# Row-wise cosine similarity of two 8192 × 8192 float32 matrices

A Trainium2 kernel in Tile, and a series of changes to it. Each change is traced through the code, then its result is given.

The first 60 row tiles are handled as 30 groups of two tiles each. SP loads x and y of a group alternately into three SBUF slots, TensorE turns each `landed` semaphore into `for_act` and `for_dve`, ACT squares and sums both halves of every slot, and DVE forms the x·y sums, holding the last 4096 columns of x in the PSUM tile `side`. These loops are ordered by hand-counted semaphores that `take` waits for and subtracts. The last four row tiles are loaded in the pieces listed in `PIECES`, where the `Queue` and `Ring` classes count marks per engine and emit the waits. Norms, the added `EPS` and reciprocals follow on ACT and DVE, TensorE transposes the results into rows, and two DMAs store them.

## The reference

~~~python
import numpy as np
def setup_inputs():
    return {
        "x": np.random.randn(8192, 8192).astype(np.float32),
        "y": np.random.randn(8192, 8192).astype(np.float32),
    }
def reference(x: np.ndarray, y: np.ndarray) -> np.ndarray:
    x_norm = np.linalg.norm(x, axis=1, keepdims=True)
    y_norm = np.linalg.norm(y, axis=1, keepdims=True)
    return np.sum(x * y, axis=1) / (x_norm.squeeze() * y_norm.squeeze() + 1e-8)
import numpy as _np_drawn
_drawn = setup_inputs
def setup_inputs():
    _np_drawn.random.seed(166764961)
    return _drawn()
~~~

## The kernel

This version passes the check below.

~~~python
from contextlib import ExitStack
import concourse.bass as bass
import concourse.tile as tile
from concourse import bass_utils, mybir
from concourse._compat import with_exitstack
FP32 = mybir.dt.float32
U8 = mybir.dt.uint8
ALU = mybir.AluOpType
ACTF = mybir.ActivationFunctionType
AX = mybir.AxisListType
EPS = 1e-8
XX, YY, XY = 0, 1, 2
def lead_with_first_load(nc):
    blocks = nc.m.functions[0].blocks
    body = next(b for b in blocks if any(i.opcode == "DMACopy" for i in b.instructions))
    load = next(i for i in body.instructions if i.opcode == "DMACopy")
    assert not load.sync_info.on_wait
    opening = blocks[0]
    head = list(opening.instructions)
    at = next(n for n, i in enumerate(head) if i.opcode == "Drain" and i.engine == load.engine)
    body.instructions = [i for i in body.instructions if i.name != load.name]
    opening.instructions = head[:at] + [load] + head[at:]
class Queue:
    def __init__(self, engine, sem):
        self.engine, self.sem, self.count, self.seen = engine, sem, 0, {}
    def wait(self, *marks):
        need = {}
        for sem, n in marks:
            if self.seen.get(id(sem), 0) < n:
                need[id(sem)] = (sem, max(n, need.get(id(sem), (sem, 0))[1]))
        for key, (sem, n) in need.items():
            self.engine.wait_ge(sem, n)
            self.seen[key] = n
    def done(self, ins):
        ins.then_inc(self.sem, 1)
        self.count += 1
        return self.sem, self.count
@with_exitstack
def kernel_body(
    ctx: ExitStack,
    tc: tile.TileContext,
    x: bass.AP,
    y: bass.AP,
    out: bass.AP,
):
    nc = tc.nc
    nc.at_finalize(lead_with_first_load)
    P = nc.NUM_PARTITIONS
    n_rows, K = x.shape
    nt = n_rows // P
    NB, SLOTS = 4, 3
    G = (nt - NB) // 2
    R = G // SLOTS
    SIDE, BANK, VJUNK = 4096, 512, 3072
    CUT = 2 * K - SIDE
    xg = x[0:G * 2 * P, :].rearrange("(r a p j) k -> r a p (j k)", a=SLOTS, p=P, j=2)
    yg = y[0:G * 2 * P, :].rearrange("(r a p j) k -> r a p (j k)", a=SLOTS, p=P, j=2)
    xv = x.rearrange("(t p) k -> t p k", p=P)
    yv = y.rearrange("(t p) k -> t p k", p=P)
    PIECES = [
        [("x", 8192, "A"), ("y", 8192, "A")],
        [("x", 8192, "A"), ("y", 8192, "A")],
        [("x", 8192, "A"), ("y", 4096, "A"), ("y", 4096, "A")],
        [("x", 4096, "A"), ("y", 3072, "A"), ("x", 2432, "A"), ("y", 1792, "A"),
         ("y", 1408, "A"), ("x", 1024, "A"), ("y", 640, "A"), ("y", 640, "A"),
         ("x", 640, "V"), ("y", 256, "A"), ("y", 384, "A")],
    ]
    sb = ctx.enter_context(tc.tile_pool(name="sb", bufs=1))
    ps = ctx.enter_context(tc.tile_pool(name="ps", bufs=1, space=bass.MemoryType.PSUM))
    slots = [sb.tile([P, 2 * K], FP32, name=f"slot{s}") for s in range(SLOTS)]
    side = ps.tile([P, SIDE], FP32, name="side")
    junk = sb.tile([P, K], U8, name="junk")
    vjunk = sb.tile([P, VJUNK], U8, name="vjunk")
    gsum = sb.tile([P, 3, R, 2 * SLOTS], FP32, name="gsum")
    gnorm = sb.tile([P, 2, 2 * G], FP32, name="gnorm")
    gden = sb.tile([P, 2 * G], FP32, name="gden")
    part = sb.tile([P, 1], FP32, name="part")
    bsum = sb.tile([P, 3, NB], FP32, name="bsum")
    bnorm = sb.tile([P, 2, NB], FP32, name="bnorm")
    bden = sb.tile([P, NB], FP32, name="bden")
    base = sb.tile([P, 3], FP32, name="base")
    fin = sb.tile([P, 1], FP32, name="fin")
    ident = sb.tile([P, P], FP32, name="ident")
    dummy = sb.tile([P, 1], FP32, name="dummy")
    orow = sb.tile([G, P, 2], FP32, name="orow")
    dots = sb.tile([NB, P], FP32, name="dots")
    orl = sb.tile([NB, P], FP32, name="orl")
    def sem(name):
        return tc.alloc_semaphore(name)
    landed = [sem(f"landed{s}") for s in range(SLOTS)]
    for_act, for_dve = sem("for_act"), sem("for_dve")
    squared, x_squared, y_squared, partial, x_used, y_used = (
        sem(n) for n in ("squared", "x_squared", "y_squared", "partial", "x_used", "y_used"))
    act, dve, pe, pool = (
        Queue(e, sem(n)) for e, n in (
            (nc.scalar, "act"), (nc.vector, "dve"), (nc.tensor, "pe"), (nc.gpsimd, "pool")))
    sp = Queue(nc.sync, None)
    def take(engine, s, n=1):
        engine.wait_ge(s, n).then_inc(s, -n)
    def square(src, acc, into=junk):
        return nc.scalar.activation(out=into, in_=src, func=ACTF.Square, accum_out=acc)
    def dot(a, b, acc, into, init=0.0):
        return nc.vector.tensor_tensor_reduce(
            out=into, in0=a, in1=b, scale=1.0, scalar=init, op0=ALU.mult, op1=ALU.add,
            accum_out=acc)
    def load(src, m):
        return nc.sync.dma_start(out=slots[m % SLOTS], in_=src).then_inc(landed[m % SLOTS], 16)
    class Piece:
        def __init__(self, b, n):
            self.which, self.w, self.engine = PIECES[b][n]
            before = [q for q in PIECES[b][:n] if q[0] == self.which]
            self.i, a = len(before), sum(q[1] for q in before)
            half = slots[b % SLOTS]
            xs, ys = half[:, a:a + self.w], half[:, K + a:K + a + self.w]
            self.x, self.src = xs, xs if self.which == "x" else ys
            self.dram = (xv if self.which == "x" else yv)[nt - NB + b, :, a:a + self.w]
            self.mark = (sem(f"piece{b}_{n}"), 16)
            self.over = []
    pieces = [[Piece(b, n) for n in range(len(PIECES[b]))] for b in range(NB)]
    with tc.tile_critical():
        load(xg[0, 0], 0)
        load(yg[0, 0], 1)
        load(xg[0, 1], 2)
        with nc.sync.Fori(0, R - 1) as r:
            for m in range(SLOTS, 3 * SLOTS):
                g, src = m // 2, (yg if m % 2 else xg)
                if (m - SLOTS) % 2:
                    take(nc.sync, y_squared)
                    take(nc.sync, y_used)
                else:
                    take(nc.sync, x_used)
                load(src[r + g // SLOTS, g % SLOTS], m)
        for m in range(2 * G - 3, 2 * G):
            if (m - SLOTS) % 2:
                take(nc.sync, y_squared)
                take(nc.sync, y_used)
            else:
                take(nc.sync, x_used)
            g, src = m // 2, (yg if m % 2 else xg)
            load(src[g // SLOTS, g % SLOTS], m)
        with nc.tensor.Fori(0, R):
            for m in range(2 * SLOTS):
                take(nc.tensor, landed[m % SLOTS], 16)
                nc.tensor.sem_inc(for_act, 1)
                nc.tensor.sem_inc(for_dve, 1)
        act.done(nc.scalar.memzero(dummy))
        act.wait((act.sem, 1))
        act.done(nc.scalar.sqrt(out=dummy, in_=dummy))
        with nc.scalar.Fori(0, R) as r:
            for m in range(2 * SLOTS):
                s, q, c = slots[m % SLOTS], (YY if m % 2 else XX), m // 2 * 2
                take(nc.scalar, for_act)
                for j in range(2):
                    square(s[:, j * K:(j + 1) * K], gsum[:, q, r, c + j:c + j + 1]).then_inc(
                        squared, 1)
                    take(nc.scalar, squared)
                nc.scalar.sem_inc(y_squared if m % 2 else x_squared, 1)
        with nc.vector.Fori(0, R) as r:
            for a in range(SLOTS):
                xt, yt, c = slots[2 * a % SLOTS], slots[(2 * a + 1) % SLOTS], 2 * a
                take(nc.vector, for_dve)
                nc.vector.tensor_copy(out=side, in_=xt[:, CUT:])
                take(nc.vector, for_dve)
                take(nc.vector, x_squared)
                dot(xt[:, K:CUT], yt[:, K:CUT], part, xt[:, K:CUT]).then_inc(partial, 1)
                dot(xt[:, 0:K], yt[:, 0:K], gsum[:, XY, r, c:c + 1], xt[:, 0:K]).then_inc(
                    x_used, 1)
                take(nc.vector, partial)
                dot(side, yt[:, CUT:], gsum[:, XY, r, c + 1:c + 2], side, part).then_inc(
                    partial, 1)
                take(nc.vector, partial)
                nc.vector.sem_inc(y_used, 1)
        pool.done(nc.gpsimd.memset(ident, 0.0))
        pool.wait((pool.sem, 1))
        identity = pool.done(nc.gpsimd.affine_select(
            out=ident, in_=ident, compare_op=ALU.not_equal, fill=1.0, base=0,
            pattern=[[-1, P]], channel_multiplier=1))
        class Ring:
            def __init__(self, tile_, queue):
                self.tile, self.queue, self.at, self.live = tile_, queue, 0, []
            def room(self, w):
                if self.at + w > self.tile.shape[-1]:
                    self.at = 0
                a, self.at = self.at, self.at + w
                old = [k for k in self.live if k[0] < a + w and k[1] > a]
                self.live = [k for k in self.live if k not in old] + [(a, a + w, None)]
                self.queue.wait(*[k[2] for k in old])
                return self.tile[:, a:a + w]
            def done(self, ins):
                a, b, _ = self.live.pop()
                mark = self.queue.done(ins)
                self.live.append((a, b, mark))
                return mark
        ring = {"A": Ring(junk, act), "V": Ring(vjunk, dve)}
        def reciprocal(norm, den, squared, dotted):
            dve.wait(squared, dotted)
            m = dve.done(nc.vector.tensor_mul(out=den, in0=norm[:, 0], in1=norm[:, 1]))
            dve.wait(m)
            m = dve.done(nc.vector.tensor_scalar_add(out=den, in0=den, scalar1=EPS))
            dve.wait(m)
            return dve.done(nc.vector.reciprocal(out=den, in_=den))
        def flat(t):
            return t.rearrange("p q r c -> p q (r c)")
        def take_slot(b):
            m = 2 * G - SLOTS + b
            if b < SLOTS:
                if m % 2:
                    take(nc.sync, y_squared)
                    take(nc.sync, y_used)
                else:
                    take(nc.sync, x_used)
            else:
                sp.wait(*freed[b - SLOTS])
        freed = {}
        stores = []
        last = NB - 1
        for b in range(NB):
            ny = sum(1 for q in pieces[b] if q.which == "y")
            nx = len(pieces[b]) - ny
            parts, m_zero = bsum[:, :, b:b + 1], None
            if ny > 1:
                m = max(nx, ny - 1 if b == last else ny)
                parts = sb.tile([P, 3, m], FP32, name=f"parts{b}")
                m_zero = dve.done(nc.vector.memzero(parts))
            take_slot(b)
            for p in pieces[b]:
                nc.sync.dma_start(out=p.src, in_=p.dram).then_inc(p.mark[0], 16)
            marks = []
            xmarks = []
            for n, p in enumerate(pieces[b]):
                chained = b == last and n == len(pieces[b]) - 1
                if not chained:
                    acc = parts[:, XX if p.which == "x" else YY, p.i:p.i + 1]
                    xy, init = parts[:, XY, p.i:p.i + 1], 0.0
                else:
                    dve.wait(*marks)
                    m_base = dve.done(nc.vector.tensor_reduce(
                        out=base, in_=parts, axis=AX.X, op=ALU.add))
                    acc, xy, init = fin, bsum[:, XY, b:b + 1], base[:, XY:XY + 1]
                zero = [m_zero] if m_zero else []
                if p.engine == "A":
                    act.wait(p.mark, *zero)
                    mk = ring["A"].done(square(p.src, acc, ring["A"].room(p.w)))
                else:
                    dve.wait(p.mark, *zero)
                    mk = ring["V"].done(dot(p.src, p.src, acc, ring["V"].room(p.w)))
                marks.append(mk)
                if p.which == "x":
                    xmarks.append((p.mark, mk))
                else:
                    over = p.w > VJUNK
                    dve.wait(p.mark, *zero, *[q[0] for q in xmarks],
                             *([q[1] for q in xmarks] if over else []),
                             *([m_base] if chained else []))
                    if over:
                        mk_dot = dve.done(dot(p.x, p.src, xy, p.x, init))
                    else:
                        mk_dot = ring["V"].done(
                            dot(p.x, p.src, xy, ring["V"].room(p.w), init))
                    marks.append(mk_dot)
                if chained:
                    m_fin, m_dot = mk, marks[-1]
                if b == last and n == 5:
                    act.wait(m_sum)
                    m_norm = act.done(nc.scalar.activation(
                        out=bnorm[:, :, 0:last], in_=bsum[:, 0:2, 0:last], func=ACTF.Sqrt))
                    m_den = reciprocal(bnorm[:, :, 0:last], bden[:, 0:last], m_norm, m_sum)
            if ny > 1 and b != last:
                dve.wait(*marks)
                m_sum = dve.done(nc.vector.tensor_reduce(
                    out=bsum[:, :, b:b + 1], in_=parts, axis=AX.X, op=ALU.add))
            freed[b] = marks
            if b == 0:
                act.wait(*[k for k in marks if k[0] is act.sem])
                m_norm = act.done(nc.scalar.activation(
                    out=gnorm, in_=flat(gsum)[:, 0:2], func=ACTF.Sqrt))
                m_g = reciprocal(gnorm, gden, m_norm, marks[-1])
                dve.wait(m_g)
                m_g = dve.done(nc.vector.tensor_mul(
                    out=gden, in0=flat(gsum)[:, XY], in1=gden))
                rows = []
                for j in range(2):
                    t = side[0:G, j * BANK:j * BANK + P]
                    pe.wait(identity, m_g)
                    mk = pe.done(nc.tensor.transpose(
                        out=t, in_=gden[:, j:2 * G:2], identity=ident))
                    dve.wait(mk)
                    rows.append(dve.done(nc.vector.tensor_copy(out=orow[:, :, j], in_=t)))
                stored = (sem("stored_groups"), 16)
            if b == 2:
                sp.wait(*rows)
                nc.sync.dma_start(
                    out=out[0:G * 2 * P].rearrange("(g q) -> g q", q=2 * P),
                    in_=orow.rearrange("g p j -> g (p j)")).then_inc(stored[0], 16)
        psl = [side[0:NB, j * BANK:j * BANK + P] for j in range(2, 4)]
        act.wait(m_base)
        m_xn = act.done(nc.scalar.activation(
            out=bnorm[:, 0, last:], in_=base[:, XX:XX + 1], func=ACTF.Sqrt))
        act.wait(m_fin)
        m_yn = act.done(nc.scalar.activation(
            out=bnorm[:, 1, last:], in_=fin, func=ACTF.Sqrt, bias=base[:, YY:YY + 1]))
        pe.wait(identity, m_dot)
        m_xy = pe.done(nc.tensor.transpose(out=psl[0], in_=bsum[:, XY, :], identity=ident))
        act.wait(m_xy)
        m_dots = act.done(nc.scalar.copy(out=dots, in_=psl[0]))
        dve.wait(m_xn, m_yn)
        mk = dve.done(nc.vector.tensor_scalar(
            out=bden[:, last:], in0=bnorm[:, 1, last:], scalar1=bnorm[:, 0, last:],
            scalar2=EPS, op0=ALU.mult, op1=ALU.add))
        dve.wait(mk)
        mk = dve.done(nc.vector.reciprocal(out=bden[:, last:], in_=bden[:, last:]))
        pe.wait(m_den, mk)
        mk = pe.done(nc.tensor.transpose(out=psl[1], in_=bden, identity=ident))
        dve.wait(mk, m_dots)
        mk = dve.done(nc.vector.tensor_mul(out=orl, in0=psl[1], in1=dots))
        sp.wait(mk)
        stored_last = (sem("stored_last"), 16)
        nc.sync.dma_start(
            out=out.rearrange("(t p) -> t p", p=P)[nt - NB:, :], in_=orl).then_inc(
                stored_last[0], 16)
        sp.wait(stored, stored_last)
_INS = ['x', 'y']
_OUTS = [((8192,), 'float32')]
def kernel(**inputs):
    import numpy as _np
    import concourse.bacc as _bacc
    import concourse.tile as _tile
    from concourse import mybir as _mybir
    from concourse.bass_utils import run_bass_kernel_spmd as _run
    nc = _bacc.Bacc("TRN2", target_bir_lowering=False, num_devices=1)
    arrays, args = {}, []
    for name in _INS:
        a = _np.ascontiguousarray(inputs[name])
        if a.dtype.kind in "iu":
            a = a.astype(_np.int64)
        arrays[f"in_{name}_dram"] = a
        args.append(nc.dram_tensor(f"in_{name}_dram", a.shape, _mybir.dt.from_np(a.dtype), kind="ExternalInput").ap())
    for i, (shape, dtype) in enumerate(_OUTS):
        dt = _mybir.dt.from_np(_np.dtype(dtype))
        args.append(nc.dram_tensor(f"out_{i}_dram", shape, dt, kind="ExternalOutput").ap())
    with _tile.TileContext(nc) as tc:
        kernel_body(tc, *args)
    r = _run(nc, [arrays], core_ids=[0])
    got = tuple(r.results[0][f"out_{i}_dram"] for i in range(len(_OUTS)))
    return got[0]
~~~

## The check

Each version is built for the chip and then run in the instruction-level simulator with its race detector on. The run must end, and the outputs must be finite and agree with the reference within bounds. A version can fail by a data race (a PSUM bank conflict among them), a semaphore race, a deadlock, NaN or inf, wrong values, a read of memory that it has not written, or a refusal by the build. The simulator fills memory that was never written with NaN and refuses most reads of bytes that still belong to an earlier tile. Tile gives a tile its slot at its first write; tiles of one tag take their slots in the order in which the code first writes them, while other ready work may be reordered; a deadlock over slots is found when the kernel is built.

## Change 1, to the kernel above

~~~diff
--- before.py
+++ after.py
@@ -191,6 +191,13 @@
                 mark = self.queue.done(ins)
                 self.live.append((a, b, mark))
                 return mark
+        manys = {}
+        for b in range(NB):
+            ny = sum(1 for q in pieces[b] if q.which == "y")
+            if ny > 1:
+                m = max(len(pieces[b]) - ny, ny - 1 if b == NB - 1 else ny)
+                parts = sb.tile([P, 3, m], FP32, name=f"parts{b}")
+                manys[b] = parts, pool.done(nc.gpsimd.memset(parts, 0.0))
         ring = {"A": Ring(junk, act), "V": Ring(vjunk, dve)}
         def reciprocal(norm, den, squared, dotted):
             dve.wait(squared, dotted)
~~~

The change adds a loop ahead of the rings that allocates a `parts{b}` tile for each batch with several y pieces, zeroes it on GpSimd and stores it in `manys`. Two things are to be checked: whether the main loop's own `parts{b}` tile can get its slot in the `bufs=1` pool `sb`, and whether its `memzero` is ordered against GpSimd's `memset` on any bytes they share.

`parts = sb.tile([P, 3, m], FP32, name=f"parts{b}")` now stands in two loops. By `PIECES`, `ny` is 1 for batches 0 and 1, 2 for batch 2 and 7 for batch 3, so each loop makes a `parts2` of `[128, 3, 2]` and a `parts3` of `[128, 3, 6]`. The name is the tag and `sb` has `bufs=1`: one slot per tag for two tiles.

Both tiles of a tag get their first write under the one `with tc.tile_critical():`, by `nc.gpsimd.memset(parts, 0.0)` and by `nc.vector.memzero(parts)`. The section is atomic for scheduling, so it needs both slots at once. The first tile returns its slot only after its accessor, the `memset` inside that same section, has run. The section waits for the slot and the slot waits for the section.

The `memzero` also has no wait on `pool.sem`; the marks stored in `manys` are never passed to `dve.wait`. On shared bytes the two engines' writes would be unordered, but slots are settled at build, before the race detector runs.

Verdict: it deadlocks.

Result: the version deadlocked.

~~~text
DeadlockException: Deadlock detected!
Tile parts2_276 (needed by I-400, InstNoOp from kernel.py::120) is waiting for a slot of tag 'parts2' (without tag= or offset=, a tile's tag is its name) of pool 'sb' (bufs=1); all of that tag's slots are held by parts2_228.
Tile parts3_304 (needed by I-400, InstNoOp from kernel.py::120) is waiting for a slot of tag 'parts3' (without tag= or offset=, a tile's tag is its name) of pool 'sb' (bufs=1); all of that tag's slots are held by parts3_230.
If the tiles on a line above must be live at the same time, raise bufs= for their tag or give some of them another tag.
  line 348, in kernel: with _tile.TileContext(nc) as tc:
~~~

## Change 2, to the kernel above

~~~diff
--- before.py
+++ after.py
@@ -260,7 +260,7 @@
                     marks.append(mk_dot)
                 if chained:
                     m_fin, m_dot = mk, marks[-1]
-                if b == last and n == 5:
+                if b == last and n == 4:
                     act.wait(m_sum)
                     m_norm = act.done(nc.scalar.activation(
                         out=bnorm[:, :, 0:last], in_=bsum[:, 0:2, 0:last], func=ACTF.Sqrt))
~~~

The change issues the `Sqrt` over `bsum[:, 0:2, 0:last]` and the `reciprocal` into `bden` after piece 4 of the last batch instead of piece 5. Two things are to be checked: whether `m_sum` covers every write to the `bsum` columns read there, and whether the waits ACT and DVE now meet earlier depend only on work that can finish without the pieces behind them.

`m_sum` marks the `tensor_reduce` into `bsum[:, :, b:b + 1]` for batch 2, which stands behind `dve.wait(*marks)`. Columns 0 and 1 of `XX` and `YY` are written by ACT's squares of batches 0 and 1, where `parts` is `bsum[:, :, b:b + 1]` itself. Batch 2's marks carry higher counts of `act.sem`, and a count of n needs n marked ACT instructions finished. The reduce therefore follows those squares, and `m_sum` covers all three columns of `bsum[:, 0:2, 0:last]`.

In batch 3 `memzero(parts)` is the next DVE mark after `m_sum`, and ACT waits for it as `zero` before piece 0. `act.wait(m_sum)` after piece 4 finds a higher count in `seen` and emits nothing. ACT has only the squares of pieces 0 to 4 of this batch ahead of the `Sqrt`. DVE waits for that `m_norm` in `reciprocal` with only this batch's `memzero` and the dots of pieces 1, 3 and 4 ahead. SP issues all eleven loads behind `freed[0]` and `rows`, both marks of batch 0. No work ahead of either wait needs piece 5, so both are met.

Verdict: it passes the check.

Result: the version passed the check.

## Change 3, to the kernel above

~~~diff
--- before.py
+++ after.py
@@ -150,11 +150,9 @@
             for m in range(2 * SLOTS):
                 s, q, c = slots[m % SLOTS], (YY if m % 2 else XX), m // 2 * 2
                 take(nc.scalar, for_act)
-                for j in range(2):
-                    square(s[:, j * K:(j + 1) * K], gsum[:, q, r, c + j:c + j + 1]).then_inc(
-                        squared, 1)
-                    take(nc.scalar, squared)
-                nc.scalar.sem_inc(y_squared if m % 2 else x_squared, 1)
+                square(s[:, 0:K], gsum[:, q, r, c:c + 1])
+                square(s[:, K:], gsum[:, q, r, c + 1:c + 2]).then_inc(
+                    y_squared if m % 2 else x_squared, 1)
         with nc.vector.Fori(0, R) as r:
             for a in range(SLOTS):
                 xt, yt, c = slots[2 * a % SLOTS], slots[(2 * a + 1) % SLOTS], 2 * a
~~~

The change drops the `squared` handshake in the ACT loop and attaches the `x_squared` or `y_squared` increment to the second of the two `square` calls. Two things are to be checked: whether consecutive `square` calls that write all of `junk` are ordered with each other, and whether the second one's increment also implies that the first has finished with its slot and `gsum`.

`square` writes `into=junk` by default, and `junk` is `[P, K]`, 8192 one-byte columns. Each of the two calls covers 8192 elements, so both write all of `junk`. The first call now has no `then_inc`, and no wait stands between it and the second. ACT's queue is strict FIFO, yet the Trainium skill's page "ScalarE: Activation LUTs" gives back-to-back ACTIVATEs an overlap of about 93 ns, so the second can start before the first has finished. At m = 0, in the first pass, the second write of `junk` is unordered against the first: a data race.

At the second place the counts balance, with one increment of `x_squared` or `y_squared` per slot and one `take` for it. What that increment says about the first call rests on queue order alone. The pair of `junk` writes is issued before any taker can pass, so it is met first.

`junk` is scratch that no instruction reads, and the sums go to separate columns of `gsum`, so the order of the two `junk` writes cannot change the result. The check's ordering rule is what breaks.

Verdict: it fails with a data race.

Result: the version failed with a data race.

~~~text
RaceCondition: Single-core race (core 0)
WRITE(junk_65) without proper synchronization with prior op WRITE(junk_65) which is Activation instruction #3, but this WRITE is only synchronized with Activation instructions through #1.
Prior Instruction I-149 : ACT Activation out=[dt.uint8@junk_65_set:[[8192, 128], [1, 8192]], dt.float32@gsum_67_set:R[Activation_tmp_451][[180, 128], [1, 1]]] in=[dt.float32@slot0_61_set:[[16384, 128], [1, 8192]], 0, 1, 0] func=ActivationFunctionType.Square 
Current Instruction I-150 : ACT Activation out=[dt.uint8@junk_65_set:[[8192, 128], [1, 8192]], dt.float32@gsum_67_set:R[Activation_tmp_457][[180, 128], [1, 1]]] in=[dt.float32@slot0_61_set+8192:[[16384, 128], [1, 8192]], 0, 1, 0] func=ActivationFunctionType.Square  update:S[x_squared]++1
~~~

## Change 4, to the kernel above

~~~diff
--- before.py
+++ after.py
@@ -175,23 +175,12 @@
         identity = pool.done(nc.gpsimd.affine_select(
             out=ident, in_=ident, compare_op=ALU.not_equal, fill=1.0, base=0,
             pattern=[[-1, P]], channel_multiplier=1))
-        class Ring:
-            def __init__(self, tile_, queue):
-                self.tile, self.queue, self.at, self.live = tile_, queue, 0, []
-            def room(self, w):
-                if self.at + w > self.tile.shape[-1]:
-                    self.at = 0
-                a, self.at = self.at, self.at + w
-                old = [k for k in self.live if k[0] < a + w and k[1] > a]
-                self.live = [k for k in self.live if k not in old] + [(a, a + w, None)]
-                self.queue.wait(*[k[2] for k in old])
-                return self.tile[:, a:a + w]
-            def done(self, ins):
-                a, b, _ = self.live.pop()
-                mark = self.queue.done(ins)
-                self.live.append((a, b, mark))
-                return mark
-        ring = {"A": Ring(junk, act), "V": Ring(vjunk, dve)}
+        ring = {"A": 0, "V": 0}
+        def room(engine, w):
+            tile_, size = (junk, K) if engine == "A" else (vjunk, VJUNK)
+            a = ring[engine] if ring[engine] + w <= size else 0
+            ring[engine] = a + w
+            return tile_[:, a:a + w]
         def reciprocal(norm, den, squared, dotted):
             dve.wait(squared, dotted)
             m = dve.done(nc.vector.tensor_mul(out=den, in0=norm[:, 0], in1=norm[:, 1]))
@@ -240,10 +229,10 @@
                 zero = [m_zero] if m_zero else []
                 if p.engine == "A":
                     act.wait(p.mark, *zero)
-                    mk = ring["A"].done(square(p.src, acc, ring["A"].room(p.w)))
+                    mk = act.done(square(p.src, acc, room("A", p.w)))
                 else:
                     dve.wait(p.mark, *zero)
-                    mk = ring["V"].done(dot(p.src, p.src, acc, ring["V"].room(p.w)))
+                    mk = dve.done(dot(p.src, p.src, acc, room("V", p.w)))
                 marks.append(mk)
                 if p.which == "x":
                     xmarks.append((p.mark, mk))
@@ -252,12 +241,8 @@
                     dve.wait(p.mark, *zero, *[q[0] for q in xmarks],
                              *([q[1] for q in xmarks] if over else []),
                              *([m_base] if chained else []))
-                    if over:
-                        mk_dot = dve.done(dot(p.x, p.src, xy, p.x, init))
-                    else:
-                        mk_dot = ring["V"].done(
-                            dot(p.x, p.src, xy, ring["V"].room(p.w), init))
-                    marks.append(mk_dot)
+                    marks.append(dve.done(
+                        dot(p.x, p.src, xy, p.x if over else room("V", p.w), init)))
                 if chained:
                     m_fin, m_dot = mk, marks[-1]
                 if b == last and n == 5:
~~~

The change replaces the `Ring` class with a `room` function that hands out columns of `junk` and `vjunk` without tracking or waiting on earlier users. Two things are to be checked: whether an ACT `square` that reuses columns of `junk` is ordered after the one that last wrote them, and whether a DVE `dot` that reuses columns of `vjunk` is ordered likewise.

`room("A", w)` hands out columns of `junk`, K = 8192 wide, and starts again at 0 when `ring[engine] + w` exceeds the size. In batch 0 both pieces are 8192 wide. The x square takes columns 0 to 8192 and sets `ring["A"]` to 8192; the y square wraps to 0 and takes the same columns. Between them stands `act.wait(p.mark, *zero)`, where `p.mark` is the y piece's load and `zero` is empty, since `m_zero` is None in batch 0. ACT waits for a DMA there and not for the x square's mark, so two writes of all of `junk` are unordered: a data race.

On DVE the dots of batches 0 to 2 are 8192 or 4096 wide, above `VJUNK` = 3072, and write `p.x` in place. In batch 3 the 3072-wide dot fills `vjunk`, and the 1792-wide dot wraps to 0 behind waits on loads and `m_zero` only. That second fault comes three batches later, so ACT's pair is met first.

Both buffers are scratch that is never read, so the order of these writes cannot change the results; the check's ordering rule is broken.

Verdict: it fails with a data race.

Result: the version failed with a data race.

~~~text
RaceCondition: Single-core race (core 0)
WRITE(junk_65) without proper synchronization with prior op WRITE(junk_65) which is Activation instruction #123, but this WRITE is only synchronized with Activation instructions through #122.
Prior Instruction I-233 : ACT Activation wait:S[piece0_0]>=16 out=[dt.uint8@junk_65_set:[[8192, 128], [1, 8192]], dt.float32@bsum_71_set:[[12, 128], [1, 1]]] in=[dt.float32@slot0_61_set:[[16384, 128], [1, 8192]], 0, 1, 0] func=ActivationFunctionType.Square  update:S[act]++1
Current Instruction I-235 : ACT Activation wait:S[piece0_1]>=16 out=[dt.uint8@junk_65_set:[[8192, 128], [1, 8192]], dt.float32@bsum_71_set+4:[[12, 128], [1, 1]]] in=[dt.float32@slot0_61_set+8192:[[16384, 128], [1, 8192]], 0, 1, 0] func=ActivationFunctionType.Square  update:S[act]++1
~~~

## Change 5, on top of change 2

This one passes the check and is taken as given; a later change starts from it.

~~~diff
--- before.py
+++ after.py
@@ -10,6 +10,7 @@
 AX = mybir.AxisListType
 EPS = 1e-8
 XX, YY, XY = 0, 1, 2
+DVE = mybir.EngineType.DVE
 def lead_with_first_load(nc):
     blocks = nc.m.functions[0].blocks
     body = next(b for b in blocks if any(i.opcode == "DMACopy" for i in b.instructions))
@@ -17,7 +18,8 @@
     assert not load.sync_info.on_wait
     opening = blocks[0]
     head = list(opening.instructions)
-    at = next(n for n, i in enumerate(head) if i.opcode == "Drain" and i.engine == load.engine)
+    at = 1 + next(n for n, i in enumerate(head)
+                  if i.opcode == "ISA" and i.engine == load.engine)
     body.instructions = [i for i in body.instructions if i.name != load.name]
     opening.instructions = head[:at] + [load] + head[at:]
 class Queue:
@@ -60,10 +62,11 @@
     PIECES = [
         [("x", 8192, "A"), ("y", 8192, "A")],
         [("x", 8192, "A"), ("y", 8192, "A")],
-        [("x", 8192, "A"), ("y", 4096, "A"), ("y", 4096, "A")],
-        [("x", 4096, "A"), ("y", 3072, "A"), ("x", 2432, "A"), ("y", 1792, "A"),
-         ("y", 1408, "A"), ("x", 1024, "A"), ("y", 640, "A"), ("y", 640, "A"),
-         ("x", 640, "V"), ("y", 256, "A"), ("y", 384, "A")],
+        [("x", 8192, "A"), ("y", 4736, "A"), ("y", 3456, "A")],
+        [("x", 3968, "A"), ("y", 3200, "A"), ("x", 2176, "A"), ("y", 640, "V"),
+         ("y", 1024, "A"), ("y", 1280, "A"), ("x", 896, "A"), ("y", 896, "A"),
+         ("x", 768, "A"), ("y", 384, "A"), ("y", 384, "A"), ("x", 384, "V"),
+         ("y", 384, "A")],
     ]
     sb = ctx.enter_context(tc.tile_pool(name="sb", bufs=1))
     ps = ctx.enter_context(tc.tile_pool(name="ps", bufs=1, space=bass.MemoryType.PSUM))
@@ -155,7 +158,7 @@
                         squared, 1)
                     take(nc.scalar, squared)
                 nc.scalar.sem_inc(y_squared if m % 2 else x_squared, 1)
-        with nc.vector.Fori(0, R) as r:
+        with nc.Fori(0, R, engines=(DVE,), head_slot={DVE: 80}) as r:
             for a in range(SLOTS):
                 xt, yt, c = slots[2 * a % SLOTS], slots[(2 * a + 1) % SLOTS], 2 * a
                 take(nc.vector, for_dve)
@@ -191,6 +194,13 @@
                 mark = self.queue.done(ins)
                 self.live.append((a, b, mark))
                 return mark
+        manys = {}
+        for b in range(NB):
+            ny = sum(1 for q in pieces[b] if q.which == "y")
+            if ny > 1:
+                m = max(len(pieces[b]) - ny, ny - 1 if b == NB - 1 else ny)
+                parts = sb.tile([P, 3, m], FP32, name=f"parts{b}")
+                manys[b] = parts, pool.done(nc.gpsimd.memset(parts, 0.0))
         ring = {"A": Ring(junk, act), "V": Ring(vjunk, dve)}
         def reciprocal(norm, den, squared, dotted):
             dve.wait(squared, dotted)
@@ -215,13 +225,9 @@
         stores = []
         last = NB - 1
         for b in range(NB):
-            ny = sum(1 for q in pieces[b] if q.which == "y")
-            nx = len(pieces[b]) - ny
             parts, m_zero = bsum[:, :, b:b + 1], None
-            if ny > 1:
-                m = max(nx, ny - 1 if b == last else ny)
-                parts = sb.tile([P, 3, m], FP32, name=f"parts{b}")
-                m_zero = dve.done(nc.vector.memzero(parts))
+            if b in manys:
+                parts, m_zero = manys[b]
             take_slot(b)
             for p in pieces[b]:
                 nc.sync.dma_start(out=p.src, in_=p.dram).then_inc(p.mark[0], 16)
@@ -265,7 +271,7 @@
                     m_norm = act.done(nc.scalar.activation(
                         out=bnorm[:, :, 0:last], in_=bsum[:, 0:2, 0:last], func=ACTF.Sqrt))
                     m_den = reciprocal(bnorm[:, :, 0:last], bden[:, 0:last], m_norm, m_sum)
-            if ny > 1 and b != last:
+            if b in manys and b != last:
                 dve.wait(*marks)
                 m_sum = dve.done(nc.vector.tensor_reduce(
                     out=bsum[:, :, b:b + 1], in_=parts, axis=AX.X, op=ALU.add))
~~~

## Change 6, on top of change 5

~~~diff
--- before.py
+++ after.py
@@ -10,8 +10,7 @@
 AX = mybir.AxisListType
 EPS = 1e-8
 XX, YY, XY = 0, 1, 2
-DVE = mybir.EngineType.DVE
-def lead_with_first_load(nc):
+def first_load_and_last_wait(nc):
     blocks = nc.m.functions[0].blocks
     body = next(b for b in blocks if any(i.opcode == "DMACopy" for i in b.instructions))
     load = next(i for i in body.instructions if i.opcode == "DMACopy")
@@ -22,6 +21,14 @@
                   if i.opcode == "ISA" and i.engine == load.engine)
     body.instructions = [i for i in body.instructions if i.name != load.name]
     opening.instructions = head[:at] + [load] + head[at:]
+    closing = blocks[-1]
+    for b in blocks:
+        waits = [i for i in b.instructions
+                 if i.sync_info and any(
+                     "stored" in (w.ant_name or "") for w in i.sync_info.on_wait)]
+        if waits:
+            b.instructions = [i for i in b.instructions if i.name not in {w.name for w in waits}]
+            closing.instructions = waits + list(closing.instructions)
 class Queue:
     def __init__(self, engine, sem):
         self.engine, self.sem, self.count, self.seen = engine, sem, 0, {}
@@ -46,7 +53,7 @@
     out: bass.AP,
 ):
     nc = tc.nc
-    nc.at_finalize(lead_with_first_load)
+    nc.at_finalize(first_load_and_last_wait)
     P = nc.NUM_PARTITIONS
     n_rows, K = x.shape
     nt = n_rows // P
@@ -92,8 +99,8 @@
         return tc.alloc_semaphore(name)
     landed = [sem(f"landed{s}") for s in range(SLOTS)]
     for_act, for_dve = sem("for_act"), sem("for_dve")
-    squared, x_squared, y_squared, partial, x_used, y_used = (
-        sem(n) for n in ("squared", "x_squared", "y_squared", "partial", "x_used", "y_used"))
+    squared, x_squared, y_squared, partial, used = (
+        sem(n) for n in ("squared", "x_squared", "y_squared", "partial", "used"))
     act, dve, pe, pool = (
         Queue(e, sem(n)) for e, n in (
             (nc.scalar, "act"), (nc.vector, "dve"), (nc.tensor, "pe"), (nc.gpsimd, "pool")))
@@ -108,6 +115,7 @@
             accum_out=acc)
     def load(src, m):
         return nc.sync.dma_start(out=slots[m % SLOTS], in_=src).then_inc(landed[m % SLOTS], 16)
+    again = [*landed, for_act, for_dve, squared, x_squared, y_squared, partial]
     class Piece:
         def __init__(self, b, n):
             self.which, self.w, self.engine = PIECES[b][n]
@@ -117,8 +125,7 @@
             xs, ys = half[:, a:a + self.w], half[:, K + a:K + a + self.w]
             self.x, self.src = xs, xs if self.which == "x" else ys
             self.dram = (xv if self.which == "x" else yv)[nt - NB + b, :, a:a + self.w]
-            self.mark = (sem(f"piece{b}_{n}"), 16)
-            self.over = []
+            self.mark = (again.pop() if again and b == NB - 1 else sem(f"piece{b}_{n}"), 16)
     pieces = [[Piece(b, n) for n in range(len(PIECES[b]))] for b in range(NB)]
     with tc.tile_critical():
         load(xg[0, 0], 0)
@@ -127,18 +134,10 @@
         with nc.sync.Fori(0, R - 1) as r:
             for m in range(SLOTS, 3 * SLOTS):
                 g, src = m // 2, (yg if m % 2 else xg)
-                if (m - SLOTS) % 2:
-                    take(nc.sync, y_squared)
-                    take(nc.sync, y_used)
-                else:
-                    take(nc.sync, x_used)
+                take(nc.sync, used)
                 load(src[r + g // SLOTS, g % SLOTS], m)
         for m in range(2 * G - 3, 2 * G):
-            if (m - SLOTS) % 2:
-                take(nc.sync, y_squared)
-                take(nc.sync, y_used)
-            else:
-                take(nc.sync, x_used)
+            sp.wait((used, m - 2 * G + SLOTS + 1))
             g, src = m // 2, (yg if m % 2 else xg)
             load(src[g // SLOTS, g % SLOTS], m)
         with nc.tensor.Fori(0, R):
@@ -146,9 +145,10 @@
                 take(nc.tensor, landed[m % SLOTS], 16)
                 nc.tensor.sem_inc(for_act, 1)
                 nc.tensor.sem_inc(for_dve, 1)
-        act.done(nc.scalar.memzero(dummy))
-        act.wait((act.sem, 1))
-        act.done(nc.scalar.sqrt(out=dummy, in_=dummy))
+        nc.scalar.memzero(dummy).then_inc(squared, 1)
+        take(nc.scalar, squared)
+        nc.scalar.sqrt(out=dummy, in_=dummy).then_inc(squared, 1)
+        take(nc.scalar, squared)
         with nc.scalar.Fori(0, R) as r:
             for m in range(2 * SLOTS):
                 s, q, c = slots[m % SLOTS], (YY if m % 2 else XX), m // 2 * 2
@@ -158,7 +158,7 @@
                         squared, 1)
                     take(nc.scalar, squared)
                 nc.scalar.sem_inc(y_squared if m % 2 else x_squared, 1)
-        with nc.Fori(0, R, engines=(DVE,), head_slot={DVE: 80}) as r:
+        with nc.vector.Fori(0, R) as r:
             for a in range(SLOTS):
                 xt, yt, c = slots[2 * a % SLOTS], slots[(2 * a + 1) % SLOTS], 2 * a
                 take(nc.vector, for_dve)
@@ -167,12 +167,13 @@
                 take(nc.vector, x_squared)
                 dot(xt[:, K:CUT], yt[:, K:CUT], part, xt[:, K:CUT]).then_inc(partial, 1)
                 dot(xt[:, 0:K], yt[:, 0:K], gsum[:, XY, r, c:c + 1], xt[:, 0:K]).then_inc(
-                    x_used, 1)
+                    used, 1)
                 take(nc.vector, partial)
                 dot(side, yt[:, CUT:], gsum[:, XY, r, c + 1:c + 2], side, part).then_inc(
                     partial, 1)
                 take(nc.vector, partial)
-                nc.vector.sem_inc(y_used, 1)
+                take(nc.vector, y_squared)
+                nc.vector.sem_inc(used, 1)
         pool.done(nc.gpsimd.memset(ident, 0.0))
         pool.wait((pool.sem, 1))
         identity = pool.done(nc.gpsimd.affine_select(
@@ -212,13 +213,8 @@
         def flat(t):
             return t.rearrange("p q r c -> p q (r c)")
         def take_slot(b):
-            m = 2 * G - SLOTS + b
             if b < SLOTS:
-                if m % 2:
-                    take(nc.sync, y_squared)
-                    take(nc.sync, y_used)
-                else:
-                    take(nc.sync, x_used)
+                sp.wait((used, SLOTS + 1 + b))
             else:
                 sp.wait(*freed[b - SLOTS])
         freed = {}
@@ -294,8 +290,8 @@
                     rows.append(dve.done(nc.vector.tensor_copy(out=orow[:, :, j], in_=t)))
                 stored = (sem("stored_groups"), 16)
             if b == 2:
-                sp.wait(*rows)
-                nc.sync.dma_start(
+                act.wait(*rows)
+                nc.scalar.dma_start(
                     out=out[0:G * 2 * P].rearrange("(g q) -> g q", q=2 * P),
                     in_=orow.rearrange("g p j -> g (p j)")).then_inc(stored[0], 16)
         psl = [side[0:NB, j * BANK:j * BANK + P] for j in range(2, 4)]
~~~

The change merges `x_used` and `y_used` into `used`, stores `orow` from ACT, moves the last waits, and reuses the loop semaphores in `again` as piece marks of the last batch. Two things are to be checked: whether each semaphore popped from `again` is zero with no loop user left when its load is issued, and whether SP's counts of `used` match the slots freed.

`again.pop()` takes from the end, so batch 3's pieces 0 to 8 get `partial`, `y_squared`, `x_squared`, `squared`, `for_dve`, `for_act` and `landed[2]` down to `landed[0]`; pieces 9 to 12 get new semaphores. Increments and takes balance: `partial` 60, `x_squared` and `y_squared` 30 each, `squared` 2 + 120, `for_act` and `for_dve` 60 each, every `landed` 20 × 16. Batch 3's loads follow `sp.wait(*freed[0])`, marks of ACT and DVE work issued behind their loops. DVE's last `for_dve` needs TensorE's final `sem_inc`, behind its last `landed` take. All nine are zero with no loop user left, and `take` never fills `seen`.

`used` rises six times per pass, 60 in all. SP takes 54 in nine passes, then waits for 1, 2, 3 for m = 57 to 59 and 4, 5, 6 in `take_slot`. Count 1 then is the 55th rise, for m = 54 in slot 0, which m = 57 refills. An x count follows `x_squared` and its dots; a y count follows the last `partial` and `y_squared`. Each count matches its slot. ACT's store of `orow` stands behind `act.wait(*rows)`.

Verdict: it passes the check.

Result: the version passed the check.

## Change 7, on top of change 2

~~~diff
--- before.py
+++ after.py
@@ -17,9 +17,18 @@
     assert not load.sync_info.on_wait
     opening = blocks[0]
     head = list(opening.instructions)
-    at = next(n for n, i in enumerate(head) if i.opcode == "Drain" and i.engine == load.engine)
+    at = 1 + next(n for n, i in enumerate(head)
+                  if i.opcode == "ISA" and i.engine == load.engine)
     body.instructions = [i for i in body.instructions if i.name != load.name]
     opening.instructions = head[:at] + [load] + head[at:]
+    closing = blocks[-1]
+    for b in blocks:
+        waits = [i for i in b.instructions
+                 if i.sync_info and any(
+                     "stored" in (w.ant_name or "") for w in i.sync_info.on_wait)]
+        if waits:
+            b.instructions = [i for i in b.instructions if i.name not in {w.name for w in waits}]
+            closing.instructions = waits + list(closing.instructions)
 class Queue:
     def __init__(self, engine, sem):
         self.engine, self.sem, self.count, self.seen = engine, sem, 0, {}
@@ -60,10 +69,11 @@
     PIECES = [
         [("x", 8192, "A"), ("y", 8192, "A")],
         [("x", 8192, "A"), ("y", 8192, "A")],
-        [("x", 8192, "A"), ("y", 4096, "A"), ("y", 4096, "A")],
-        [("x", 4096, "A"), ("y", 3072, "A"), ("x", 2432, "A"), ("y", 1792, "A"),
-         ("y", 1408, "A"), ("x", 1024, "A"), ("y", 640, "A"), ("y", 640, "A"),
-         ("x", 640, "V"), ("y", 256, "A"), ("y", 384, "A")],
+        [("x", 8192, "A"), ("y", 4736, "A"), ("y", 3456, "A")],
+        [("x", 3968, "A"), ("y", 3200, "A"), ("x", 2176, "A"), ("y", 640, "V"),
+         ("y", 1024, "A"), ("y", 1280, "A"), ("x", 896, "A"), ("y", 896, "A"),
+         ("x", 768, "A"), ("y", 384, "A"), ("y", 384, "A"), ("x", 384, "V"),
+         ("y", 384, "A")],
     ]
     sb = ctx.enter_context(tc.tile_pool(name="sb", bufs=1))
     ps = ctx.enter_context(tc.tile_pool(name="ps", bufs=1, space=bass.MemoryType.PSUM))
~~~

The change re-cuts the last two batches' `PIECES`, places the first load after SP's first `ISA` instruction, and moves the waits on the `stored` semaphores into the closing block. Two things are to be checked: whether the moved waits still hold the kernel's end until both stores land, and whether the new pieces tile `K` with each y piece's x columns loaded and waited for.

`sp.wait(stored, stored_last)` puts two waits for 16 on SP, on `stored_groups` and `stored_last`, the semaphores whose names contain "stored". They are moved whole to the head of `blocks[-1]`, the last block. Both stores are issued by SP in the body, so neither wait stands ahead of its own producer. The Trainium skill's page "DMA: Bandwidth & Descriptors" states that the full 16 means all data has landed. SP cannot pass the head of the last block before both stores have landed.

Batch 2's y pieces are 4736 + 3456 = 8192. Batch 3's x pieces end at 3968, 6144, 7040, 7808 and 8192. Its y pieces end at 3200 behind x to 3968; 3840, 4864 and 6144 behind x to 6144; 7040 behind 7040; 7424 and 7808 behind 7808; 8192 behind 8192. Each dot waits for every earlier x load through `xmarks`. The 4736, 3456 and 3200 pieces exceed `VJUNK` = 3072 and overwrite `p.x`, and they add the x squares' marks. `parts3` has max(5, 7) = 7 columns for indices 0 to 6.

Verdict: it passes the check.

Result: the version passed the check.

## Change 8, on top of change 7

~~~diff
--- before.py
+++ after.py
@@ -10,7 +10,8 @@
 AX = mybir.AxisListType
 EPS = 1e-8
 XX, YY, XY = 0, 1, 2
-def lead_with_first_load(nc):
+ACT, DVE = mybir.EngineType.Activation, mybir.EngineType.DVE
+def first_load_and_last_wait(nc):
     blocks = nc.m.functions[0].blocks
     body = next(b for b in blocks if any(i.opcode == "DMACopy" for i in b.instructions))
     load = next(i for i in body.instructions if i.opcode == "DMACopy")
@@ -53,7 +54,7 @@
     out: bass.AP,
 ):
     nc = tc.nc
-    nc.at_finalize(lead_with_first_load)
+    nc.at_finalize(first_load_and_last_wait)
     P = nc.NUM_PARTITIONS
     n_rows, K = x.shape
     nt = n_rows // P
@@ -153,9 +154,11 @@
                 take(nc.tensor, landed[m % SLOTS], 16)
                 nc.tensor.sem_inc(for_act, 1)
                 nc.tensor.sem_inc(for_dve, 1)
-        act.done(nc.scalar.memzero(dummy))
-        act.wait((act.sem, 1))
-        act.done(nc.scalar.sqrt(out=dummy, in_=dummy))
+        with nc.Fori(0, 1, engines=(ACT,), head_slot={ACT: 66}):
+            nc.scalar.memzero(dummy).then_inc(squared, 1)
+            take(nc.scalar, squared)
+            nc.scalar.sqrt(out=dummy, in_=dummy).then_inc(squared, 1)
+            take(nc.scalar, squared)
         with nc.scalar.Fori(0, R) as r:
             for m in range(2 * SLOTS):
                 s, q, c = slots[m % SLOTS], (YY if m % 2 else XX), m // 2 * 2
@@ -165,7 +168,7 @@
                         squared, 1)
                     take(nc.scalar, squared)
                 nc.scalar.sem_inc(y_squared if m % 2 else x_squared, 1)
-        with nc.vector.Fori(0, R) as r:
+        with nc.Fori(0, R, engines=(DVE,), head_slot={DVE: 66}) as r:
             for a in range(SLOTS):
                 xt, yt, c = slots[2 * a % SLOTS], slots[(2 * a + 1) % SLOTS], 2 * a
                 take(nc.vector, for_dve)
@@ -201,6 +204,13 @@
                 mark = self.queue.done(ins)
                 self.live.append((a, b, mark))
                 return mark
+        manys = {}
+        for b in range(NB):
+            ny = sum(1 for q in pieces[b] if q.which == "y")
+            if ny > 1:
+                m = max(len(pieces[b]) - ny, ny - 1 if b == NB - 1 else ny)
+                parts = sb.tile([P, 3, m], FP32, name=f"parts{b}")
+                manys[b] = parts, pool.done(nc.gpsimd.memset(parts, 0.0))
         ring = {"A": Ring(junk, act), "V": Ring(vjunk, dve)}
         def reciprocal(norm, den, squared, dotted):
             dve.wait(squared, dotted)
@@ -275,7 +285,7 @@
                     m_norm = act.done(nc.scalar.activation(
                         out=bnorm[:, :, 0:last], in_=bsum[:, 0:2, 0:last], func=ACTF.Sqrt))
                     m_den = reciprocal(bnorm[:, :, 0:last], bden[:, 0:last], m_norm, m_sum)
-            if ny > 1 and b != last:
+            if b in manys and b != last:
                 dve.wait(*marks)
                 m_sum = dve.done(nc.vector.tensor_reduce(
                     out=bsum[:, :, b:b + 1], in_=parts, axis=AX.X, op=ALU.add))
~~~

The change wraps ACT's `dummy` warm-up in a one-pass `Fori`, gives that and the DVE loop a `head_slot`, and adds `manys` with GpSimd-zeroed `parts{b}` tiles. Two things are to be checked: whether `squared` returns to zero before ACT's main loop, and whether the `parts{b}` tiles still allocated in the batch loop can share `sb` with the same-named tiles in `manys`.

The one-pass `Fori` raises `squared` by 1 on `memzero`, takes 1, raises it by 1 on `sqrt` and takes 1, all on ACT. It is back at 0 before ACT's main loop, which raises and takes it once per square. The first place holds.

The diff adds `manys` but leaves `if ny > 1:` and its `parts = sb.tile([P, 3, m], FP32, name=f"parts{b}")` in the batch loop of the version it starts from. Batch 2 has 2 y pieces and batch 3 has 8, so `parts2` (m = 2) and `parts3` (m = 7) are each allocated twice. The tag is the name and `sb` has `bufs=1`, so each pair has one slot.

All the first writes, GpSimd's `memset` and DVE's `memzero`, lie inside the single `tile_critical`, which is scheduled as one unit and needs both tiles of a pair at once. The earlier tile frees its slot only after its `memset`, inside that unit, has run. The unit waits for the slot and the slot for the unit: a deadlock at build. The `memzero` also lacks a wait on `pool.sem`, but no instruction runs to show it.

Verdict: it deadlocks.

Result: the version deadlocked.

~~~text
DeadlockException: Deadlock detected!
Tile parts2_286 (needed by I-417, InstNoOp from kernel.py::131) is waiting for a slot of tag 'parts2' (without tag= or offset=, a tile's tag is its name) of pool 'sb' (bufs=1); all of that tag's slots are held by parts2_238.
Tile parts3_314 (needed by I-417, InstNoOp from kernel.py::131) is waiting for a slot of tag 'parts3' (without tag= or offset=, a tile's tag is its name) of pool 'sb' (bufs=1); all of that tag's slots are held by parts3_240.
If the tiles on a line above must be live at the same time, raise bufs= for their tag or give some of them another tag.
  line 361, in kernel: with _tile.TileContext(nc) as tc:
~~~

## Change 9, to the kernel above

~~~diff
--- before.py
+++ after.py
@@ -167,9 +167,7 @@
                     x_used, 1)
                 take(nc.vector, partial)
                 dot(side, yt[:, CUT:], gsum[:, XY, r, c + 1:c + 2], side, part).then_inc(
-                    partial, 1)
-                take(nc.vector, partial)
-                nc.vector.sem_inc(y_used, 1)
+                    y_used, 1)
         pool.done(nc.gpsimd.memset(ident, 0.0))
         pool.wait((pool.sem, 1))
         identity = pool.done(nc.gpsimd.affine_select(
~~~

The change attaches the `y_used` increment to the last `dot` of each DVE step and removes the `partial` wait that followed that `dot`. Two things are to be checked: whether the increment implies that every `dot` reading `yt` has finished, and whether the next step's writes to `side` and `part` are ordered after the `dot` that uses both.

`y_used` still rises once per step, 30 times in all, against SP's 27 takes in its loop, 1 in the tail and 2 in `take_slot`. It fires when the last `dot` completes. The first `dot` was already taken through `partial`, and the second stands ahead in DVE's strict FIFO queue. The counts at this place balance.

The last `dot` reads `side` and `part` and writes `side` in place. At a = 1 the next step opens with `take(nc.vector, for_dve)` and `nc.vector.tensor_copy(out=side, in_=xt[:, CUT:])`. `for_dve` is raised by TensorE when a load has landed and says nothing about the last `dot`. The `take` of `partial` after the last `dot` is gone, and `y_used` is taken by SP alone. The Trainium skill's page "VectorE: DVE Perf Modes" states that the drain between DVE ops is no data-visibility fence. The copy's write of `side` is therefore unordered against the `dot`'s write of it: a data race.

`part` has the same fault, read by the last `dot` and rewritten by the next step's first `dot`. The copy is issued before that one, so `side` is met first.

Verdict: it fails with a data race.

Result: the version failed with a data race.

~~~text
RaceCondition: Single-core race (core 0)
WRITE(side_64) without proper synchronization with prior op WRITE(side_64) which is DVE instruction #6, but this WRITE is only synchronized with DVE instructions through #3.
Prior Instruction I-198 : DVE TENSOR_TENSOR_REDUCE out=[dt.float32@side_64_set:[[4096, 128], [1, 4096]], dt.float32@gsum_67_set:R[DVE_tmp_543][[180, 128], [1, 1]]] in=[dt.float32@side_64_set:[[4096, 128], [1, 4096]], dt.float32@slot1_62_set+12288:[[16384, 128], [1, 4096]], dt.float32@part_70_set:[[1, 128], [1, 1]], 1] isa_opcode=174 verify=True op_name=TENSOR_TENSOR_REDUCE rd1_en=True subdim=0 shape=CustomDveShape.TTSS imm2=0.0 row=1 perf_max=0 stateful=False 
Current Instruction I-200 : DVE TensorCopy out=[dt.float32@side_64_set:[[4096, 128], [1, 4096]]] in=[dt.float32@slot2_63_set+12288:[[16384, 128], [1, 4096]]] 
~~~
